# A change to a kernel

A Trainium2 kernel in raw Bass. Each change is traced through the code before it is run; then its result is given, and at the end why.

## The inputs

From the reference program:

~~~python
D_MODEL = 1024
BATCH = 1
SEQ = 512
DEPTH = 2
GRID_W = 64
CTX_LEN = 256
N_MOD = 9
FFN_DIM = 256 * ((8 * D_MODEL // 3 + 255) // 256)
SSD_P = 64
SSD_HEADS = D_MODEL // SSD_P
SSD_DI = SSD_HEADS * SSD_P
SSD_G = 2
SSD_N = 128
D_CONV = 5
CONV_CH = SSD_DI + 2 * SSD_G * SSD_N
CHUNK = 128
MLA_DN = 128
MLA_DR = 64
MLA_DV = 128
MLA_HEADS = D_MODEL // MLA_DV
MLA_Q_RANK = 3 * D_MODEL // 8
MLA_KV_RANK = D_MODEL // 4
GQA_HD = 64
GQA_HQ = D_MODEL // GQA_HD
GQA_HKV = GQA_HQ // 4
GQA_REP = GQA_HQ // GQA_HKV
WINDOW = 128
QBLK = 128
ROPE_BASE = 10000.0
EPS = 1e-6
N_EVEN = (DEPTH + 1) // 2
N_ODD = DEPTH // 2
_E0 = SSD_DI
_E1 = _E0 + CONV_CH
_E2 = _E1 + 2 * SSD_HEADS
_E3 = _E2 + MLA_Q_RANK
_E4 = _E3 + MLA_KV_RANK
E_SPLITS = [_E0, _E1, _E2, _E3, _E4]
E_IN = _E4 + MLA_DR
MIX_E = SSD_DI + MLA_HEADS * MLA_DV
O_SPLITS = [GQA_HQ * GQA_HD, GQA_HQ * GQA_HD + GQA_HKV * GQA_HD]
O_IN = GQA_HQ * GQA_HD + 2 * GQA_HKV * GQA_HD
F32 = jnp.float32
~~~

The reference program's inputs, by name, type and shape:

~~~text
x: float32 [1, 512, 1024]
c: float32 [1, 1024]
ctx: float32 [1, 256, 1024]
c_ctx: float32 [1024]
w_mod: float32 [2, 1024, 9216]
b_mod: float32 [2, 9216]
w_ff1_in: float32 [2, 1024, 5632]
w_ff1_out: float32 [2, 2816, 1024]
w_ff2_in: float32 [2, 1024, 5632]
w_ff2_out: float32 [2, 2816, 1024]
w_in_e: float32 [1, 1024, 3296]
conv_w: float32 [1, 5, 1536]
conv_b: float32 [1, 1536]
dt_bias: float32 [1, 2, 16]
a_log: float32 [1, 2, 16]
d_skip: float32 [1, 16]
ssd_norm: float32 [1, 1024]
mla_qa_norm: float32 [1, 384]
w_qb: float32 [1, 384, 1536]
mla_kv_norm: float32 [1, 256]
w_kvb: float32 [1, 256, 2048]
mla_qn_norm: float32 [1, 128]
mla_qr_norm: float32 [1, 64]
mla_kn_norm: float32 [1, 128]
mla_kr_norm: float32 [1, 64]
w_out_e: float32 [1, 2048, 1024]
w_in_o: float32 [1, 1024, 1536]
gqa_q_norm: float32 [1, 64]
gqa_k_norm: float32 [1, 64]
sink: float32 [1, 16]
w_out_o: float32 [1, 1024, 1024]
~~~

## The kernel

This version passes the check below. Parts that the changes do not touch are left out, as marked.

~~~python
from contextlib import ExitStack
import numpy as np
import concourse.bass as bass
from concourse import mybir
F32 = mybir.dt.float32
F32R = mybir.dt.float32r
ACT = mybir.ActivationFunctionType
ALU = mybir.AluOpType
AX = mybir.AxisListType.X
P = 128
D = 1024
DB = D // P
SEQ, CTX = 512, 256
T = SEQ + CTX
# ... lines 15 to 22 left out
MH, DN, DR, DV = 8, 128, 64, 128
QH, KVH, HD = 16, 4, 64
PART = (8, 8, 6)
RING = 4
SLOT = 8 * P
C_ID, C_ONE, C_BLK, C_UF, C_UB, C_TF, C_TB, C_MP, C_MN, C_SW, C_COS, C_SIN = (
# ... lines 29 to 31 left out
VA_MOD, VA_C, VA_CC, VA_N = 0, 72, 80, 88
VB_MOD, VB_SSD, VB_QA, VB_KV, VB_QN, VB_KN, VB_QR, VB_KR, VB_GQ, VB_GK, VB_CB, VB_N = (
    0, 72, 80, 83, 85, 86, 87, 88, 89, 90, 91, 103)
VC_N = 60
# ... lines 36 to 67 left out
        items.append(dict(kind="qa", i=i, start=i == 0, stop=i == 2, rope=False, t=T))
    for i in range(2):
        items.append(dict(kind="ckv", i=i, start=i == 0, stop=i == 1, rope=False, t=T))
    items.append(dict(kind="kr", i=0, start=True, stop=True, rope=True, t=T))
# ... lines 72 to 76 left out
        items.append(dict(kind="gk", i=i, start=True, stop=True, rope=True, t=T))
    for i in range(8):
        items.append(dict(kind="gq", i=i, start=True, stop=True, rope=True, t=SEQ))
# ... lines 80 to 86 left out
def build(nc, a, out):
# ... lines 88 to 90 left out
    with ExitStack() as ctx:
        def sb(name, cols):
            return ctx.enter_context(nc.sbuf_tensor(name, [P, cols], F32))
        def sem(name):
            return ctx.enter_context(nc.semaphore(name))
        ps = ctx.enter_context(nc.psum_tensor("ps", [P, 4096], F32))
        def pair(p, n=T):
            return ps[:, 1024 * p:1024 * p + n]
        def bank(b, c0=0, c1=512):
            return ps[:, 512 * b + c0:512 * b + c1]
        h_sb = sb("h_sb", DB * T)
        arena = -(-nc.sbuf_base // 32) * 32
        def at(name, first, cols, dt=F32):
            return nc.alloc_sbuf_tensor_at(name, [P, cols], dt, offset=arena + 4 * first)
        u_sb = at("u_sb", 0, 8 * T)
        big = at("big", 8 * T, 22 * T)
        mix = at("mix", 30 * T, 21 * T)
# ... lines 108 to 124 stand in the diff
        stat = sb("stat", 32)
        h = h_sb[:, :].rearrange("p (b t) -> p b t", t=T)
        u = u_sb[:, :].rearrange("p (b t) -> p b t", t=T)
        u_hi, u_lo, hid_hi, hid_lo, hid_f = (
            x[:, :].rearrange("p (b t) -> p b t", t=T) for x in (u_hi, u_lo, hid_hi, hid_lo, hid_f))
        def c_(at, n=P):
            return cst[:, at:at + n]
        ident, ones, blk64 = c_(C_ID), c_(C_ONE), c_(C_BLK)
# ... lines 133 to 172 left out
        dcb = dec[:, 192:384].rearrange("p (c h) -> p c h", c=NT)
        assert 4 * PADC + 5 * T <= 14848 and 15808 <= 21 * T
        const_in, x_in, rows_in = sem("const_in"), sem("x_in"), sem("rows_in")
        w_full = [sem(f"w_full{i}") for i in range(RING)]
        w_used = sem("w_used")
# ... lines 178 to 186 stand in the diff
        f_silu, f_prod, f_hi, f_lo = sem("f_silu"), sem("f_prod"), sem("f_hi"), sem("f_lo")
        o_res = sem("o_res")
        hn_sq, hn_raw, hn_ss, hn_ln, hn_rs, hn_n, hn_rp, hn_sin, hn_cos, hn_fin = (
            sem("hn_" + s) for s in ("sq", "raw", "ss", "ln", "rs", "n", "rp", "sin", "cos", "fin"))
        v_mm, v_done = sem("v_mm"), sem("v_done")
        at_sc, at_mk, at_m0, at_m1, at_nm, at_ex, at_sk, at_l, at_ri, at_pn, at_tr, at_pt, at_pv, at_o = (
            sem("at_" + s) for s in ("sc", "mk", "m0", "m1", "nm", "ex", "sk", "l", "ri", "pn", "tr", "pt", "pv", "o"))
        pj_ev = sem("pj_ev")
        cv_pad, cv_tap, cv_out, pad_zero = sem("cv_pad"), sem("cv_tap"), sem("cv_out"), sem("pad_zero")
        dt_abs, dt_exp, dt_ln, dt_dt, dt_da = (sem("dt_" + s) for s in ("abs", "exp", "ln", "dt", "da"))
        a_exp = sem("a_exp")
        tk_dt, tk_dtc, tk_x, tk_xc, tk_b, tk_bc = (sem("tk_" + s) for s in ("dt", "dtc", "x", "xc", "b", "bc"))
        dc_mm, dc_exp, dc_w = sem("dc_mm"), sem("dc_exp"), sem("dc_w")
        s_xw, s_mm, s_dec, s_st = sem("s_xw"), sem("s_mm"), sem("s_dec"), sem("s_st")
        g_mm, g_done = sem("g_mm"), sem("g_done")
        y_xdt, y_r, y_seg, y_exp, y_m, y_mm, y_out = (sem("y_" + s) for s in ("xdt", "r", "seg", "exp", "m", "mm", "out"))
        m_z, m_sq, m_ss, m_ln, m_rs, m_y = (sem("m_" + s) for s in ("z", "sq", "ss", "ln", "rs", "y"))
        out_t, out_c, out_st = sem("out_t"), sem("out_c"), sem("out_st")
        rk = lambda w: w.rearrange("(k p) n -> p k n", p=P)
        w_mod = [rk(a["w_mod"][l]) for l in range(2)]
# ... lines 207 to 213 left out
        class Filler:
            def __init__(self, sp):
                self.sp, self.n = sp, 0
            def put(self, parts, i=None, per=0, c=0):
                s = (self.n + c) % RING
                if i is None:
                    if self.n >= RING:
                        self.sp.wait_ge(w_used, self.n - RING + 1)
                else:
                    v = i * per + (self.n + c - RING + 1)
                    if not isinstance(v, int) or v > 0:
                        self.sp.wait_ge(w_used, v)
                for dst, src in parts(s):
                    self.sp.dma_start(dst, src).then_inc(w_full[s], 16)
                if i is None:
                    self.n += 1
        class Drainer:
            def __init__(self, eng):
                self.eng, self.n, self.landed = eng, 0, [0] * RING
            def get(self, i=None, per=0, c=0, parts=1):
                s = (self.n + c) % RING
                if i is None:
                    self.landed[s] += parts
                    self.n += 1
                    self.eng.wait_ge(w_full[s], 16 * self.landed[s])
                else:
                    self.eng.wait_ge(w_full[s], i * (16 * per // RING) + 16 * (self.landed[s] + c // RING + 1))
                return s
# ... lines 242 to 253 left out
        def block(w, k0, k, c0, m=P):
            return lambda s: [(slot(s, k, m), w[:, k0:k0 + k, bass.ds(c0, m)])]
        OUT = [(w_oute, 8, 8, T, 1, qn), (w_oute, 0, 8, T, 1, xs), (w_outo, 0, 8, SEQ, 4, go)]
        FF_NORM = [0, 2, 3, 5]
        FF_T = [T, T, T, SEQ]
        PARTS = range(len(PART))
        for i_f in range(4):
            for part in PARTS:
                OUT.append((w_ffo[i_f], sum(PART[:part]), PART[part], FF_T[i_f], FF_NORM[i_f], (i_f, part)))
        R_MLA, R_SSD, R_GQA = 0, 1, 2
        R_FF = lambda i_f, part: 3 + len(PART) * i_f + part
# ... lines 265 to 271 stand in the diff
                for dd in range(-RING, 0):
                    f.put(block(w, k0, nk, i * (RING * P) + dd * P), i, RING, dd)
            f.n += DB
        BASE, SPLIT = {}, {}
        n_ = m_ = 0
        def ff_names(i_f):
            return [x for part in PARTS for x in (("ffi", i_f, part), ("out", R_FF(i_f, part)))]
        for name, count in [(x, 0) for x in ff_names(0)] + [
# ... lines 280 to 282 left out
            BASE[name], SPLIT[name] = n_, m_
            if name[0] == "ffi":
                count = 2 * PART[name[2]]
                m_ += count
            if name[0] == "out":
# ... lines 288 to 297 stand in the diff
                dve.wait_ge(w_split_hi, i * per + (m + 1))
            b = (m % 2) * SLOT
            dve.tensor_tensor(w_lo[:, b:b + cols], ring[:, s * SLOT:s * SLOT + cols], w_hi[:, b:b + cols],
                              ALU.subtract).then_inc(w_split_lo, 1)
        def three_products(pe, p, m, k, hi, lo, t, start, stop):
            wh, wl = (w[:, (m % 2) * SLOT + P * k:(m % 2) * SLOT + P * k + P] for w in (w_hi, w_lo))
# ... lines 304 to 310 left out
        def bmod(g):
            v = va if g < 3 else vb
            return v[:, g % 3 * 24:g % 3 * 24 + 24].rearrange("p (q d) -> p q d", q=3)
        NORM_T = [T, T, T, T, T, SEQ]
        NORM_AFTER = [None, R_FF(0, 2), R_SSD, R_FF(1, 2), R_FF(2, 2), R_GQA]
        def h_ready(eng, n, d):
            if n == 0:
# ... lines 318 to 326 stand in the diff
                        act.wait_ge(n_ss, 8 * n + d - 1)
                act.activation(sqn[:, d % 2, :t], h[:, d, :t], ACT.Square).then_inc(n_sq, 1)
            act.wait_ge(n_ss, 8 * n + 8)
            if n == 0:
                act.wait_ge(eps_set, 1)
# ... lines 332 to 339 stand in the diff
            for d in range(DB):
                act.wait_ge(n_t, 8 * n + d + 1)
                src, dst = (hid_f[:, d % 2], u_hi[:, d]) if n in FF_NORM else (u[:, d], u[:, d])
                for t0, t1, s in SEGS:
                    if t0 < t:
                        x = act.activation(dst[:, t0:t1], src[:, t0:t1], ACT.Identity,
                                           bias=mod_group(n)[:, 0, d, s:s + 1])
                x.then_inc(n_u, 1)
        def pe_norm(pe, n):
            t = NORM_T[n]
            if n == 0:
                pe.wait_ge(const_in, 16)
            for d in range(DB):
                pe.wait_ge(n_sq, 8 * n + d + 1)
                for c0 in range(0, t, 512):
                    c1 = min(t, c0 + 512)
                    mm = pe.matmul(pair(3)[:, c0:c1], ones, sqn[:, d % 2, c0:c1], start=d == 0, stop=d == DB - 1)
# ... lines 357 to 364 stand in the diff
                    dst = hid_f[:, q % 2] if n in FF_NORM else u[:, q]
                    if n in FF_NORM and q >= 2:
                        dve.wait_ge(n_lo, 8 * FF_NORM.index(n) + q - 1)
                    for t0, t1, s in SEGS:
# ... lines 369 to 372 left out
                    x.then_inc(n_t, 1)
                d = q - 1
                if d >= 0 and n in FF_NORM:
                    dve.wait_ge(n_u, 8 * n + d + 1)
                    for t0, t1, s in SEGS:
                        if t0 < t:
                            x = dve.scalar_tensor_tensor(out=u_lo[:, d, t0:t1], in0=hid_f[:, d % 2, t0:t1],
# ... lines 380 to 445 stand in the diff
                for jj in range(2):
                    for up in range(2):
                        col = up * FFN + (sum(PART[:part]) + jj) * P
                        f.put(block(w_ffi[i_f], 0, 8, i * (2 * P) + col), i, 4, 2 * jj + up)
# ... lines 450 to 453 left out
        def pe_ffi(pe, dr, i_f, part):
            t, b, m = FF_T[i_f], FH[i_f, part], SPLIT["ffi", i_f, part]
            if part:
                pe.wait_ge(o_res, RES[R_FF(i_f, part - 1)] + DB)
            def body(i):
                for jj in range(2):
                    for up, sem_ in ((0, f_silu), (1, f_prod)):
# ... lines 461 to 471 left out
                        mm.then_inc(w_used, 1)
# ... lines 473 to 475 left out
            dr.passed(2 * PART[part])
        def act_ffi(act, ar, i_f, part):
            t, n, m, b = FF_T[i_f], BASE["ffi", i_f, part], SPLIT["ffi", i_f, part], FH[i_f, part]
            def body(i):
# ... lines 480 to 485 stand in the diff
                            act.wait_ge(w_used, v)
                        act_split(act, s, m + c, SLOT)
                    if not isinstance(i, int) or jj:
                        round_hidden(act, i * 2 + (jj - 1), 1 - jj, i * 2 + (b + jj), t)
                    act.wait_ge(w_used, i * 4 + (n + 2 * jj + 1))
# ... lines 491 to 495 left out
                    act.activation(hid_f[:, jj, :t], pair(jj, t), ACT.Silu).then_inc(f_silu, 1)
            body(0)
            with act.Fori(1, PART[part] // 2) as i:
                body(i)
            ar.passed(2 * PART[part])
        def round_hidden(act, j, q, done, t):
# ... lines 502 to 533 stand in the diff
                body(0)
# ... lines 535 to 540 stand in the diff
                s = ar.get()
                act.wait_ge(w_used, BASE["out", r] + d - 1)
# ... lines 543 to 550 stand in the diff
            for x in range(DB + 2):
                if x < DB:
                    dve_split(dve, dv.n % RING, SPLIT["out", r] + x, P * nk)
                    dv.n += 1
                if x == 0:
                    dve.wait_ge(w_used, b)
                    dve.wait_ge(f_silu, FH[i_f, part] + nk)
                    dve.tensor_tensor(hid_f[:, q, :t], hid_f[:, q, :t], pair(2 + q, t), ALU.mult).then_inc(f_prod, 1)
                if x == 1:
# ... lines 560 to 578 stand in the diff
                    if not isinstance(v, int) or v > 0:
                        pe.wait_ge(o_res, v)
                    if ff:
                        m = SPLIT["out", r] + dd
                        pe.wait_ge(w_split_lo, i * RING + (m + 1))
                    else:
                        s = dr.get(i, RING, dd)
                    for k in range(nk):
                        first, last = k == 0, k == nk - 1
                        if ff:
                            if first_round and dd == 0 and last:
                                pe.wait_ge(f_lo, FH[src] + nk)
                            mm = three_products(pe, dd % 2, m, k, hid_hi[:, k], hid_lo[:, k], t, first, last)
                            continue
                        for c0 in range(0, t, 512):
                            c1 = min(t, c0 + 512)
# ... lines 595 to 602 stand in the diff
        def dve_residual(dve, r, d):
            t, g = OUT[r][3:5]
            dve.wait_ge(w_used, BASE["out", r] + d + 1)
            for t0, t1, s in SEGS:
# ... lines 607 to 622 left out
        def item_chunk(it):
# ... lines 624 to 636 left out
            if kind == "qr":
                c0 = 2 * i * (DN + DR) + DN
                return lambda s: [(slot(s, 3)[:, :, 64 * e:64 * e + 64],
                                   w_qb[:, :, c0 + e * (DN + DR):c0 + e * (DN + DR) + 64]) for e in range(2)]
            c0 = HD * (8 * (i // 4) + i % 4)
# ... lines 642 to 645 left out
        def sync_items(f, m0, m1):
            for m in range(m0, m1):
                it = items[m]
                if it["kind"] == "kr":
                    src = w_ine[:, :, KR0:KR0 + DR]
                    s = f.n % RING
                    f.sp.wait_ge(w_used, f.n - RING + 1)
                    f.sp.dma_start(slot(s, 8)[:, :, 0:64], src).then_inc(w_full[s], 16)
# ... lines 654 to 656 left out
        def pe_items(pe, dr, m0, m1, norm_n):
            for q in range(m0, m1 + 2):
                if q < m1:
                    it = items[q]
                    nk, src = item_in(it)
# ... lines 662 to 678 left out
                    mm.then_inc(w_used, 1)
# ... lines 680 to 691 left out
                if m0 <= m < m1 and items[m]["rope"]:
# ... lines 693 to 696 left out
                    pe.matmul(bank(6), c_(C_SW), dst_of(it)[:, 0:SEQ], start=True, stop=True).then_inc(hn_rp, 1)
        def act_items(act, m0, m1, base):
            for q in range(m0, m1 + 1):
                if q < m1:
                    it = items[q]
                    t = it["t"]
                    act.wait_ge(w_used, base + q - m0 + 1)
                    if q >= 2:
                        act.wait_ge(hn_ss, q - 1)
                    act.activation(sqh[:, q % 2, :t], pair(q % 2, t), ACT.Square).then_inc(hn_sq, 1)
# ... lines 707 to 722 left out
        def dve_items(dve, m0, m1):
            for m in range(m0, m1):
# ... lines 725 to 734 left out
                if it["rope"]:
# ... lines 736 to 738 left out
                    dve.tensor_tensor(tmp, cst[:, C_SIN:C_SIN + SEQ], bank(6), ALU.mult).then_inc(hn_sin, 1)
# ... lines 740 to 742 left out
                    dve.tensor_tensor(d, d, tmp, ALU.add).then_inc(hn_fin, 1)
        def sync_v(f, which):
            for half in range(2):
                if which == "e":
                    src = w_kvb.rearrange("p k (h n) -> p k h n", n=DN + DV)[:, :, 4 * half:4 * half + 4, DN:DN + DV]
# ... lines 748 to 751 left out
        def pe_v(pe, dr, which):
            nk, m, src = (2, 512, ckv) if which == "e" else (8, P, u)
            off = 0 if which == "e" else 12
            for half in range(2):
                s = dr.get(parts=2 if which == "e" else 1)
                for n in range(NT):
# ... lines 758 to 765 left out
                    mm.then_inc(w_used if n == NT - 1 else v_mm, 1)
        def dve_v(dve, which):
            m, dst, base = (512, vt, BASE["v_e"]) if which == "e" else (P, gv, BASE["v_o"])
            off = 0 if which == "e" else 10
            for half in range(2):
                for n in range(NT):
                    if n < NT - 1:
                        dve.wait_ge(v_mm, off + 5 * half + n + 1)
                    else:
                        dve.wait_ge(w_used, base + half + 1)
                    dve.tensor_copy(dst[:, n, m * half:m * half + m], bank((half * NT + n) % 4, 0, m)).then_inc(v_done, 1)
        units = []
        for hh in range(MH):
            e = 64 * (hh % 2)
            for qt in range(NT):
# ... lines 781 to 783 left out
                at = 0
# ... lines 785 to 847 left out
        def act_attend(act, u0, u1):
            for q in range(u0, u1 + 2):
# ... lines 850 to 861 left out
                if u0 <= i:
# ... lines 863 to 866 left out
                    act.copy(probT[:, i % 2, :n], pair(2, n)).then_inc(at_pt, 1)
        def dve_attend(dve, u0, u1):
            for q in range(u0, u1 + 3):
                if q < u1:
# ... lines 871 to 873 left out
                    for c0, mk in x["masks"]:
                        dve.tensor_tensor(s[:, c0:c0 + P], mk, s[:, c0:c0 + P], ALU.add).then_inc(at_mk, 1)
# ... lines 876 to 888 left out
                if u0 <= i < u1:
# ... lines 890 to 892 left out
                    if x["sink"] is not None:
                        dve.wait_ge(at_sk, x["nsink"] + 1)
                        dve.tensor_tensor(ls, ls, stat[:, 12 + i % 4:13 + i % 4], ALU.add).then_inc(at_l, 1)
# ... lines 896 to 902 left out
                if u0 <= i < u1:
                    x = units[i]
                    dve.wait_ge(at_pv, i + 1)
                    dve.tensor_copy(x["out"], bank(6 + i % 2)[x["o"]:x["o"] + x["m"], 0:P]).then_inc(at_o, 1)
# ... lines 907 to 936 left out
        def act_proj(act):
            b = BASE["proj"]
            for q in range(len(PJ) + 1):
                if q < len(PJ):
                    kind, i = PJ[q]
                    act.wait_ge(w_used, b + q + 1)
                    if kind == "dt":
                        act.activation(dtw[:, 0, :], pair(0)[0:32, :], ACT.Identity, bias=dtb).then_inc(pj_ev, 1)
                    elif kind == "c":
# ... lines 946 to 949 left out
                        act.copy(pad[:, i % 2, 2:2 + SEQ], pair(q % 4)[:, 0:SEQ]).then_inc(cv_pad, 1)
                        act.copy(pad[:, i % 2, 4 + SEQ:4 + T], pair(q % 4)[:, SEQ:T]).then_inc(pj_ev, 1)
                    else:
                        act.activation(z[:, i, :], pair(q % 4), ACT.Silu).then_inc(pj_ev, 1)
                if q >= 2 and PJ[q - 1][0] == "c":
# ... lines 955 to 959 left out
                    act.activation(dst[:, SEQ:T], cv[:, i % 2, 2 + SEQ:2 + T], ACT.Silu, bias=bias).then_inc(cv_out, 1)
# ... lines 961 to 967 left out
        def dve_proj(dve):
# ... lines 969 to 977 left out
            for i in range(12):
# ... lines 979 to 983 left out
                for tap in range(5):
                    w = vc[:, 12 * tap + i:12 * tap + i + 1]
                    if tap:
                        dve.wait_ge(cv_tap, 5 * i + tap)
                        dve.scalar_tensor_tensor(out=y, in0=pad[:, i % 2, tap:tap + n], scalar=w, in1=y,
                                                 op0=ALU.mult, op1=ALU.add).then_inc(cv_tap, 1)
# ... lines 990 to 992 left out
            dve.scalar_tensor_tensor(out=dtw[:, 3, :], in0=dtw[:, 0, :], scalar=0.0, in1=dtw[:, 2, :],
                                     op0=ALU.max, op1=ALU.add).then_inc(dt_dt, 1)
# ... lines 995 to 1020 left out
        def dve_turn(dve):
            dve.wait_ge(tk_dt, 1)
            dve.tensor_copy(mix[:, 14848:15232], bank(0, 0, 384)).then_inc(tk_dtc, 1)
            for c in range(NT):
                dve.wait_ge(tk_x, c + 1)
                dve.tensor_copy(xtok[:, c, :], pair(1 + c % 2, 1024)).then_inc(tk_xc, 1)
            for c2 in range(3):
                dve.wait_ge(tk_b, c2 + 1)
                dve.tensor_copy(big[:, 20 * T + 512 * c2:20 * T + 512 * c2 + 512], bank(6 + c2 % 2)).then_inc(tk_bc, 1)
# ... lines 1030 to 1033 left out
        def pe_decay(pe):
# ... lines 1035 to 1037 left out
            pe.matmul(bank(0, 192, 384), ones, dtk[:, 1, :, :], start=True, stop=True).then_inc(dc_mm, 1)
        def act_decay(act):
            act.wait_ge(dc_mm, 1)
            act.activation(dec[:, 0:384], bank(0, 0, 384), ACT.Exp).then_inc(dc_exp, 1)
        STEPS = [(g, dr_, k) for g in range(2) for k in range(5) for dr_ in range(2)]
        def head_bc(v, n):
            return v.rearrange("p (h o) -> p h o", o=1).broadcast_to([P, v.shape[-1], n])
        def pool_states(pool, g):
            for q in range(10 * g, 10 * g + 10):
                _, dr_, k = STEPS[q]
# ... lines 1048 to 1058 left out
        def pe_states(pe, g):
            for q in range(10 * g, 10 * g + 10):
                _, dr_, k = STEPS[q]
# ... lines 1062 to 1071 left out
        def dve_states(dve, g):
            ndec = 8 * g
            for q in range(10 * g, 10 * g + 10):
                _, dr_, k = STEPS[q]
                c = ORDER[dr_][k]
                s = st[:, dr_, k, :]
                if k == 0:
                    dve.wait_ge(s_mm, q + 1)
                    dve.tensor_copy(s, bank(6 + q % 2)).then_inc(s_st, 1)
# ... lines 1081 to 1089 left out
                dve.tensor_tensor(s, s, bank(6 + q % 2), ALU.add).then_inc(s_st, 1)
# ... lines 1091 to 1102 left out
        def dve_gram(dve, g):
            for c in range(NT):
                dve.wait_ge(g_mm, NT * g + c + 1)
                for dr_, tri in ((0, C_TF), (1, C_TB)):
                    dve.tensor_tensor(gg[:, c, dr_, :], c_(tri), bank(6 + c % 2, 0, P), ALU.mult).then_inc(g_done, 1)
        YU = [(g, c, hf) for g in range(2) for c in range(NT) for hf in range(2)]
        def pool_y(pool, g):
            for v in range(12 * g, 12 * g + 12):
                _, c, hf = YU[v]
# ... lines 1112 to 1129 left out
        def pe_y(pe, g):
            for v in range(12 * g, 12 * g + 13):
                if v < 12 * g + 12:
# ... lines 1133 to 1142 left out
                    pe.matmul(bank(b + 2), ones, rr[:, v % 2, 1, :], start=True, stop=True).then_inc(y_seg, 1)
                w = v - 1
                if w >= 12 * g:
                    _, c, hf = YU[w]
# ... lines 1147 to 1152 left out
                    for pp in range(2):
                        for eo in range(2):
                            i = 2 * pp + eo
                            at = bank(6 + w % 2)[64 * eo:64 * eo + 64, P * pp:P * pp + P]
# ... lines 1157 to 1173 left out
        def dve_y(dve, g):
            for v in range(12 * g, 12 * g + 13):
                if v < 12 * g + 12:
                    _, c, hf = YU[v]
# ... lines 1178 to 1191 left out
                if w >= 12 * g:
                    _, c, hf = YU[w]
# ... lines 1194 to 1205 left out
        def act_merge(act):
# ... lines 1207 to 1212 left out
            for g in range(2):
# ... lines 1214 to 1216 left out
                act.activation(rsn, pair(2 + g), ACT.Ln, bias=eps, scale=1.0 / 512).then_inc(m_ln, 1)
# ... lines 1218 to 1245 left out
        def dve_ff(dve, dv, i_f):
            for part in PARTS:
                dve_ffi(dve, dv, i_f, part)
                dve_out_ff(dve, dv, R_FF(i_f, part))
        block_ = ctx.enter_context(nc.Block())
# ... lines 1251 to 1256 stand in the diff
                (rows[VA_MOD:VA_MOD + 72, 0, :], flat(a["b_mod"])[0]),
                (rows[VA_C:VA_C + 8, 0, :], flat(a["c"])[0]),
                (rows[VA_CC:VA_CC + 8, 0, :], a["c_ctx"].rearrange("(n p) -> n p", p=P)),
                (rows[VB_MOD:VB_MOD + 72, 1, :], flat(a["b_mod"])[1]),
                (rows[VB_SSD:VB_SSD + 8, 1, :], flat(a["ssd_norm"])[0]),
# ... lines 1262 to 1280 left out
            ]:
                sp.dma_start(dst, src, allow_slow_non_contiguous=True).then_inc(rows_in, 16)
            for n in range(NT):
                src = a["x"][0, P * n:P * n + P, :] if n < 4 else a["ctx"][0, P * (n - 4):P * (n - 3), :]
                sp.dma_start(xin[:, n, :], src).then_inc(x_in, 16)
# ... lines 1286 to 1299 left out
            for n in range(SEQ // P):
                sp.wait_ge(out_c, 2 * n + 2)
                sp.dma_start(out[P * n:P * n + P, :], xin[:, n, :]).then_inc(out_st, 16)
            sp.wait_ge(out_st, 16 * (SEQ // P))
        @block_.tensor
        def _(pe):
            dr = Drainer(pe)
            pe.wait_ge(const_in, 16)
# ... lines 1308 to 1310 left out
            mm.then_inc(vec_t, 1)
            pe.wait_ge(x_in, 16 * NT)
            for d in range(DB):
                if d >= 2:
                    pe.wait_ge(h_loaded, d - 1)
                for n in range(NT):
                    mm = pe.transpose(pair(d % 2)[:, P * n:P * n + P], xin[:, n, P * d:P * d + P], ident)
# ... lines 1318 to 1326 stand in the diff
            pe_v(pe, dr, "e")
            pe.wait_ge(v_done, 12)
            pe.wait_ge(hn_fin, ropes_to(n_even))
            pe.wait_ge(hn_n, norms_to(n_even))
            pe_attend(pe, 0, n_mla)
# ... lines 1332 to 1355 left out
            for n in range(SEQ // P):
                if n >= 2:
                    pe.wait_ge(out_c, 2 * (n - 1))
                for d in range(DB):
                    if n == 0:
                        pe.wait_ge(o_res, RES[R_FF(3, 2)] + d + 1)
                    mm = pe.transpose(pair(2 + n % 2, 1024)[:, P * d:P * d + P], h[:, d, P * n:P * n + P], ident)
# ... lines 1363 to 1378 stand in the diff
            ar.passed_v(2)
            ar.passed(DB + 21 + DB)
            act_items(act, 0, n_even, BASE["even"])
            act_attend(act, 0, n_mla)
            act_proj(act)
            act_decay(act)
            act_y(act, 0)
# ... lines 1386 to 1392 stand in the diff
            ar.passed_v(1)
# ... lines 1394 to 1400 stand in the diff
                act.wait_ge(w_used, n_)
                act.copy(xin[:, n, 0:512], pair(2 + n % 2, 1024)[:, 0:512]).then_inc(out_c, 1)
                act.copy(xin[:, n, 512:1024], pair(2 + n % 2, 1024)[:, 512:1024]).then_inc(out_c, 1)
# ... lines 1404 to 1422 stand in the diff
            dve_ff(dve, dv, 0)
            dve_norm(dve, 1)
            dve_items(dve, 0, n_even)
            dve_v(dve, "e")
# ... lines 1427 to 1444 left out
            dve_attend(dve, n_mla, len(units))
            dv.n = BASE["out", R_GQA]
            dve_out(dve, R_GQA)
            dve_norm(dve, 5)
# ... lines 1449 to 1462 stand in the diff
          "w_in_o", "gqa_q_norm", "gqa_k_norm", "sink", "w_out_o"]
def kernel(**inputs):
    import concourse.bacc as bacc
    from concourse.bass_utils import run_bass_kernel_spmd
# ... lines 1467 to 1478 left out
~~~

## The check

Each version is built for the chip and then run in the instruction-level simulator with its race detector on. The run must end, and the outputs must be finite and agree with the reference within bounds. A version can fail by a data race, a semaphore race, a deadlock, NaN or inf, wrong values, a read of memory that it has not written, or a refusal by the build. The simulator fills memory that was never written with NaN and refuses most reads of bytes that still belong to an earlier tile.

## Change 1, to the kernel above

~~~diff
--- before.py
+++ after.py
@@ -108,17 +108,16 @@
         u_hi, u_lo = at("u_hi", 0, 8 * T, F32R), at("u_lo", 8 * T, 8 * T, F32R)
         hid_hi, hid_lo = at("hid_hi", 16 * T, PART[0] * T, F32R), at("hid_lo", 24 * T, PART[0] * T, F32R)
         hid_f = at("hid_f", 32 * T, 2 * T)
-        m_in = [at(f"m_in{i}", x * T, 2 * D) for i, x in enumerate((20, 34))]
-        m_hi = [at(f"m_hi{i}", x * T, 2 * D, F32R) for i, x in enumerate((20, 34))]
-        m_sum, m_lo = at("m_sum", 37 * T, 6 * D), at("m_lo", 37 * T, 6 * D, F32R)
+        m_first = at("m_first", 20 * T, 8 * D)
+        m_in = at("m_in", 34 * T, 2 * D)
+        m_sum = at("m_sum", 37 * T, 6 * D)
         w_hi, w_lo = (at(n, 51 * T - 4 * SLOT + 2 * SLOT * i, 2 * SLOT, F32R) for i, n in enumerate(("w_hi", "w_lo")))
         sb("stretch", (arena - nc.sbuf_base) // 4 + 51 * T)
         ring = sb("ring", RING * SLOT)
-        ones_r = ctx.enter_context(nc.sbuf_tensor("ones_r", [P, 2], F32R))
         cst = sb("cst", C_ALL)
         va, vb, vc = sb("va", VA_N), sb("vb", VB_N), sb("vc", VC_N)
         mod = sb("mod", 6 * 48)
-        sc = sb("sc", 16)
+        sc, ct = sb("sc", 16), sb("ct", 16)
         small = sb("small", 64)
         dskip = sb("dskip", 8)
         sink = sb("sink", QH)
@@ -178,9 +177,10 @@
         eps_set = sem("eps_set")
         vec_t, vec_done, sc_done = sem("vec_t"), sem("vec_done"), sem("sc_done")
         xt_done, h_loaded = sem("xt_done"), sem("h_loaded")
+        c_in = sem("c_in")
         m_full = [sem("m_full0"), sem("m_full1")]
-        m_used, m_split_hi, m_split_lo, m_mm = sem("m_used"), sem("m_split_hi"), sem("m_split_lo"), sem("m_mm")
-        ones_set, mod_raw, mod_done = sem("ones_set"), sem("mod_raw"), sem("mod_done")
+        m_came = [sem(f"m_came{i}") for i in range(8)]
+        m_used, m_mm, mod_raw, mod_done = sem("m_used"), sem("m_mm"), sem("mod_raw"), sem("mod_done")
         n_sq, n_ss, n_ln, n_rs, n_t, n_u = (sem("n_" + s) for s in ("sq", "ss", "ln", "rs", "t", "u"))
         n_lo = sem("n_lo")
         w_split_hi, w_split_lo = sem("w_split_hi"), sem("w_split_lo")
@@ -265,7 +265,19 @@
         RUN = ([R_FF(0, x) for x in PARTS] + [R_MLA, R_SSD] + [R_FF(1, x) for x in PARTS]
                + [R_FF(2, x) for x in PARTS] + [R_GQA] + [R_FF(3, x) for x in PARTS])
         RES = {r: DB * i for i, r in enumerate(RUN)}
-        MODS = {(0, 0): 1, (0, 1): 2, (1, 0): 3, (2, 0): 4, (2, 1): 5}
+        MODS = {(0, 0): [(0, 2), (1, 1), (1, 0)], (0, 1): [(1, 2), (2, 1), (2, 0)], (0, 2): [(2, 2)],
+                (1, 0): [(3, 1), (3, 0), (3, 2)], (1, 1): [(4, 1), (4, 0), (4, 2)],
+                (2, 0): [(5, 1), (5, 0), (5, 2)]}
+        JOBS = [(0, 1), (0, 0)] + [x for key in sorted(MODS) for x in MODS[key]]
+        JOB = {x: i for i, x in enumerate(JOBS)}
+        PIECES, n_first = {}, 16
+        n_piece = n_first
+        for key in sorted(MODS):
+            PIECES[key] = []
+            for k in range(DB):
+                for slot_, x in enumerate(MODS[key]):
+                    PIECES[key].append((n_piece, x, k, slot_))
+                    n_piece += 1
         def sync_out(f, r):
             w, k0, nk = OUT[r][:3]
             with f.sp.Fori(1, DB // RING + 1) as i:
@@ -288,10 +300,17 @@
                 count = DB
                 m_ += 0 if name[1] < 3 else DB
             n_ += count
+        CHUNK = {}
+        for name in BASE:
+            if name[0] == "ffi":
+                CHUNK |= {SPLIT[name] + c: BASE[name] + c for c in range(2 * PART[name[2]])}
+            elif name[0] == "out" and name[1] >= 3:
+                CHUNK |= {SPLIT[name] + c: BASE[name] + c for c in range(DB)}
         FH = {(i_f, part): FB * i_f + sum(PART[:part]) for i_f in range(4) for part in PARTS}
         def act_split(act, s, m, cols, i=None, per=0):
             act.copy(w_hi[:, (m % 2) * SLOT:(m % 2) * SLOT + cols], ring[:, s * SLOT:s * SLOT + cols]).then_inc(w_split_hi, 1)
         def dve_split(dve, s, m, cols, i=None, per=0):
+            s = CHUNK[m] % RING
             if i is None:
                 dve.wait_ge(w_split_hi, m + 1)
             else:
@@ -318,9 +337,11 @@
                 eng.wait_ge(h_loaded, d + 1)
             else:
                 eng.wait_ge(o_res, RES[NORM_AFTER[n]] + d + 1)
-        def act_rstd(act, n):
+        def act_rstd(act, n, ar=None):
             t = NORM_T[n]
             for d in range(DB):
+                if ar is not None and d >= DB - 2:
+                    act_early(act, ar, FF_NORM.index(n), d - DB + 2)
                 h_ready(act, n, d)
                 if n or d >= 2:
                     if 8 * n + d - 1 > 0:
@@ -332,8 +353,8 @@
             act.activation(rsn[:, :t], pair(3, t), ACT.Ln, bias=eps, scale=1.0 / D).then_inc(n_ln, 1)
             act.wait_ge(n_ln, n + 1)
             act.activation(rsn[:, :t], rsn[:, :t], ACT.Exp, scale=-0.5).then_inc(n_rs, 1)
-        def act_norm(act, n):
-            act_rstd(act, n)
+        def act_norm(act, n, ar=None):
+            act_rstd(act, n, ar)
             act_shift(act, n)
         def act_shift(act, n):
             t = NORM_T[n]
@@ -357,8 +378,11 @@
                 mm.then_inc(n_ss, 1)
         def dve_norm(dve, n):
             t = NORM_T[n]
+            if n in FF_NORM:
+                for c in range(2):
+                    dve_early(dve, FF_NORM.index(n), c)
             dve.wait_ge(n_rs, n + 1)
-            dve.wait_ge(mod_done, n + 1)
+            dve.wait_ge(mod_done, max(JOB[n, 0], JOB[n, 1]) + 1)
             for q in range(DB + 1):
                 if q < DB:
                     h_ready(dve, n, q)
@@ -380,66 +404,67 @@
                                                          scalar=mod_group(n)[:, 0, d, s:s + 1],
                                                          in1=u_hi[:, d, t0:t1], op0=ALU.add, op1=ALU.subtract)
                     x.then_inc(n_lo, 1)
-        def pool_mod(pool, g):
-            if g in (1, 3, 4):
-                pool.wait_ge(n_t, 8 * ({1: 0, 3: 2, 4: 3}[g] + 1))
-            for k in range(DB):
-                for q in range(3):
-                    n = 24 * g + 3 * k + q
-                    if n % 24 >= 2:
-                        pool.wait_ge(m_used, n - 1)
-                    elif g > 0:
-                        pool.wait_ge(m_mm, 3 * g)
-                    pool.dma_start(m_in[g > 0][:, D * (n % 2):D * (n % 2) + D],
-                                   w_mod[g // 3][:, k, (g % 3 * 3 + q) * D:(g % 3 * 3 + q + 1) * D]).then_inc(m_full[n % 2], 16)
-        def dve_mod_sum(dve, g, k, q):
-            n = 24 * g + 3 * k + q
-            if n == 0:
-                dve.wait_ge(sc_done, 1)
-            if k:
-                dve.wait_ge(m_used, n - 2)
-            elif g:
-                dve.wait_ge(m_mm, 3 * g)
-            dve.wait_ge(m_full[n % 2], 16 * (n // 2 + 1))
-            w = m_in[g > 0][:, D * (n % 2):D * (n % 2) + D]
+        def mod_src(x, k):
+            g, q = x
+            return w_mod[g // 3][:, k, (g % 3 * 3 + q) * D:(g % 3 * 3 + q + 1) * D]
+        def pool_mod_first(pool):
+            for n in range(n_first):
+                if n >= 8:
+                    pool.wait_ge(m_used, n - 7)
+                pool.dma_start(m_first[:, D * (n % 8):D * (n % 8) + D],
+                               mod_src(JOBS[n // DB], n % DB)).then_inc(m_came[n % 8], 16)
+        def pool_mod(pool, i_f, part):
+            if part == 0:
+                pool.wait_ge(n_t, 8 * (FF_NORM[i_f] + 1))
+            for n, x, k, _ in PIECES[i_f, part]:
+                if n >= n_first + 2:
+                    pool.wait_ge(m_used, n - 1)
+                pool.dma_start(m_in[:, D * (n % 2):D * (n % 2) + D], mod_src(x, k)).then_inc(m_full[n % 2], 16)
+        def m_add(dve, w, k, slot_):
             for s in range(2):
-                at_, by = m_sum[:, D * (2 * q + s):D * (2 * q + s) + D], sc[:, 2 * k + s:2 * k + s + 1]
+                at_, by = m_sum[:, D * (2 * slot_ + s):D * (2 * slot_ + s) + D], sc[:, 2 * k + s:2 * k + s + 1]
                 if k:
                     x = dve.scalar_tensor_tensor(out=at_, in0=w, scalar=by, in1=at_, op0=ALU.mult, op1=ALU.add)
                 else:
                     x = dve.tensor_scalar(at_, w, by, None, ALU.mult)
             x.then_inc(m_used, 1)
-        def act_mod_hi(act, g, q):
-            if q == 0:
-                act.wait_ge(m_used, 24 * g + 24)
-            else:
-                act.wait_ge(m_mm, 3 * g + q)
-            act.copy(m_hi[g > 0][:, :], m_sum[:, 2 * D * q:2 * D * q + 2 * D]).then_inc(m_split_hi, 1)
-        def dve_mod_lo(dve, g, q):
-            dve.wait_ge(m_split_hi, 3 * g + q + 1)
-            dve.tensor_tensor(m_lo[:, 2 * D * q:2 * D * q + 2 * D], m_sum[:, 2 * D * q:2 * D * q + 2 * D],
-                              m_hi[g > 0][:, :], ALU.subtract).then_inc(m_split_lo, 1)
-        def pe_mod(pe, g, q):
-            pe.wait_ge(m_split_lo, 3 * g + q + 1)
+        def dve_mod_first(dve, job):
+            for k in range(DB):
+                n = DB * job + k
+                if n == 0:
+                    dve.wait_ge(sc_done, 1)
+                if k:
+                    dve.wait_ge(m_used, n)
+                dve.wait_ge(m_came[n % 8], 16 * (n // 8 + 1))
+                m_add(dve, m_first[:, D * (n % 8):D * (n % 8) + D], k, job)
+        def dve_mod_piece(dve, n, x, k, slot_, first, jobs):
+            if k:
+                dve.wait_ge(m_used, n - jobs + 1)
+            elif first:
+                dve.wait_ge(m_mm, first)
+            dve.wait_ge(m_full[n % 2], 16 * ((n - n_first) // 2 + 1))
+            m_add(dve, m_in[:, D * (n % 2):D * (n % 2) + D], k, slot_)
+        def pe_mod(pe, x, slot_, used):
+            pe.wait_ge(m_used, used)
+            q = x[1]
             for d in range(DB):
                 for s in range(2):
-                    at_ = bank(4, 2 * (16 * q + 2 * d + s), 2 * (16 * q + 2 * d + s) + 2)
-                    c0 = D * s + P * d
-                    pe.matmul(at_, m_hi[g > 0][:, c0:c0 + P], ones_r[:, :], start=True, stop=False)
-                    mm = pe.matmul(at_, m_lo[:, 2 * D * q + c0:2 * D * q + c0 + P], ones_r[:, :], start=False, stop=True)
+                    c0 = 16 * q + 2 * d + s
+                    mm = pe.matmul(bank(4 + slot_, c0, c0 + 1), m_sum[:, D * (2 * slot_ + s) + P * d:D * (2 * slot_ + s) + P * d + P],
+                                   ones[:, 0:1], start=True, stop=True)
             mm.then_inc(m_mm, 1)
-        def dve_mod(dve, g):
-            dve.wait_ge(m_mm, 3 * g + 3)
-            raw = bank(4, 0, 96).rearrange("p (q d s o) -> p q d s o", q=3, d=8, s=2)
+        def dve_mod(dve, x, slot_):
+            g, q = x
+            dve.wait_ge(m_mm, JOB[x] + 1)
+            raw = bank(4 + slot_, 16 * q, 16 * q + 16).rearrange("p (d s) -> p d s", s=2)
             m = mod_group(g)
-            for q in range(3):
-                for s in range(2):
-                    x = dve.scalar_tensor_tensor(out=m[:, q, :, s], in0=raw[:, q, :, s, 0],
-                                                 scalar=1.0 if q == 1 else 0.0, in1=bmod(g)[:, q, :],
-                                                 op0=ALU.add, op1=ALU.add)
-            x.then_inc(mod_raw, 1)
-            dve.wait_ge(mod_raw, g + 1)
-            dve.tensor_scalar(m[:, 2, :, :], m[:, 2, :, :], 1.0 if g % 3 == 1 else 0.5, None,
+            for s in range(2):
+                y = dve.scalar_tensor_tensor(out=m[:, q, :, s], in0=raw[:, :, s],
+                                             scalar=1.0 if q == 1 else 0.0, in1=bmod(g)[:, q, :],
+                                             op0=ALU.add, op1=ALU.add)
+            y.then_inc(mod_raw, 1)
+            dve.wait_ge(mod_raw, JOB[x] + 1)
+            dve.tensor_scalar(m[:, q, :, :], m[:, q, :, :], 0.5 if q == 2 and g % 3 != 1 else 1.0, None,
                               ALU.mult).then_inc(mod_done, 1)
         def sync_ffi(f, i_f, part):
             def body(i):
@@ -480,6 +505,8 @@
                 for jj in range(2):
                     for up in range(2):
                         c = 2 * jj + up
+                        if not part and isinstance(i, int) and not i and not jj:
+                            continue
                         s = ar.get(i, 4, c)
                         v = i * 4 + (n + c - 1)
                         if not isinstance(v, int) or v > 0:
@@ -502,32 +529,40 @@
             act.wait_ge(f_prod, done)
             dst = hid_hi[:, j:j + 1, :t] if isinstance(j, int) else hid_hi[:, bass.ds(j, 1), :t]
             act.copy(dst, hid_f[:, q:q + 1, :t]).then_inc(f_hi, 1)
+        def mods_used(i_f, part):
+            return PIECES[i_f, part][-1][0] + 1
         def dve_ffi(dve, dv, i_f, part):
-            mods = MODS.get((i_f, part))
+            pieces = PIECES.get((i_f, part))
             t, n, m, b = FF_T[i_f], BASE["ffi", i_f, part], SPLIT["ffi", i_f, part], FH[i_f, part]
+            rounds = PART[part]
+            def mods(i, jj, spot):
+                if pieces is None:
+                    return
+                u = (2 * i + jj) * 3 + spot
+                per = -(-len(pieces) // (3 * rounds))
+                jobs = len(MODS[i_f, part])
+                for piece in pieces[per * u:per * u + per]:
+                    dve_mod_piece(dve, *piece, JOB[MODS[i_f, part][0]], jobs)
             def body(i):
                 for jj in range(2):
-                    s = (dv.n + 2 * jj) % RING
-                    dve_split(dve, s, m + 2 * jj, SLOT, i, 4)
+                    if part or not isinstance(i, int) or i or jj:
+                        dve_split(dve, 0, m + 2 * jj, SLOT, i, 4)
                     j = i * 2 + (jj - 1)
                     if not isinstance(j, int) or j >= 0:
                         dve.wait_ge(w_used, i * 4 + (n + 2 * jj))
                         dve.wait_ge(f_silu, i * 2 + (b + jj))
                         q = 1 - jj
                         dve.tensor_tensor(hid_f[:, q, :t], hid_f[:, q, :t], pair(2 + q, t), ALU.mult).then_inc(f_prod, 1)
-                    if mods is not None:
-                        dve_mod_sum(dve, mods, 2 * i + jj, 0)
-                    s = (dv.n + 2 * jj + 1) % RING
-                    dve_split(dve, s, m + 2 * jj + 1, SLOT, i, 4)
-                    if mods is not None:
-                        dve_mod_sum(dve, mods, 2 * i + jj, 1)
+                    mods(i, jj, 0)
+                    if part or not isinstance(i, int) or i or jj:
+                        dve_split(dve, 0, m + 2 * jj + 1, SLOT, i, 4)
+                    mods(i, jj, 1)
                     if not isinstance(j, int) or j >= 0:
                         dve.wait_ge(f_hi, i * 2 + (b + jj))
                         d = (lambda x: x[:, j:j + 1, :t] if isinstance(j, int) else x[:, bass.ds(j, 1), :t])
                         dve.tensor_tensor(d(hid_lo), hid_f[:, q:q + 1, :t], d(hid_hi), ALU.subtract).then_inc(f_lo, 1)
-                    if mods is not None:
-                        dve_mod_sum(dve, mods, 2 * i + jj, 2)
-            if mods is not None:
+                    mods(i, jj, 2)
+            if pieces is not None:
                 for i in range(PART[part] // 2):
                     body(i)
             else:
@@ -535,6 +570,14 @@
                 with dve.Fori(1, PART[part] // 2) as i:
                     body(i)
             dv.n += 2 * PART[part]
+        def act_early(act, ar, i_f, c):
+            n = BASE["ffi", i_f, 0]
+            s = ar.get(0, 4, c)
+            if n + c > 1:
+                act.wait_ge(w_used, n + c - 1)
+            act_split(act, s, SPLIT["ffi", i_f, 0] + c, SLOT)
+        def dve_early(dve, i_f, c):
+            dve_split(dve, 0, SPLIT["ffi", i_f, 0] + c, SLOT)
         def act_out_ff(act, ar, r):
             w, k0, nk, t, g, (i_f, part) = OUT[r]
             for d in range(DB):
@@ -543,8 +586,6 @@
                 act_split(act, s, SPLIT["out", r] + d, P * nk)
                 if d == 1:
                     round_hidden(act, nk - 1, (nk - 1) % 2, FH[i_f, part] + nk, t)
-                if (i_f, part) in MODS and 1 <= d <= 3:
-                    act_mod_hi(act, MODS[i_f, part], d - 1)
         def dve_out_ff(dve, dv, r):
             w, k0, nk, t, g, (i_f, part) = OUT[r]
             b, q = BASE["out", r], (nk - 1) % 2
@@ -560,19 +601,22 @@
                     dve.wait_ge(f_hi, FH[i_f, part] + nk)
                     dve.tensor_tensor(hid_lo[:, nk - 1, :t], hid_f[:, q, :t], hid_hi[:, nk - 1, :t],
                                       ALU.subtract).then_inc(f_lo, 1)
+                jobs = MODS.get((i_f, part), [])
+                if jobs and x == 2:
+                    dve_mod(dve, jobs[0], 0)
+                    dve.wait_ge(mod_done, JOB[jobs[0]] + 1)
                 if x >= 2:
                     dve_residual(dve, r, x - 2)
-                if (i_f, part) in MODS:
-                    if 1 <= x <= 3:
-                        dve_mod_lo(dve, MODS[i_f, part], x - 1)
-                    if x == 6:
-                        dve_mod(dve, MODS[i_f, part])
+                if x == 6:
+                    for slot_, job in enumerate(jobs):
+                        if slot_:
+                            dve_mod(dve, job, slot_)
         def pe_out(pe, dr, r):
             w, k0, nk, t, g, src = OUT[r]
             ff = r >= 3
             if ff:
                 pe.wait_ge(f_lo, FH[src] + nk - 1)
-            mods = MODS.get(src) if ff else None
+            mods = MODS.get(src, []) if ff else []
             def body(i, first_round):
                 for dd in range(RING):
                     v = i * RING + (RES[r] + dd - 1)
@@ -595,8 +639,8 @@
                             mm = pe.matmul(pair(dd % 2)[:, c0:c1], slot(s, nk)[:, k, :],
                                            src[:, k, c0:c1], start=first, stop=last)
                     mm.then_inc(w_used, 1)
-                    if mods is not None and 2 <= i * RING + dd <= 4:
-                        pe_mod(pe, mods, i * RING + dd - 2)
+                    if i * RING + dd < len(mods):
+                        pe_mod(pe, mods[i * RING + dd], i * RING + dd, mods_used(*src))
             for i in range(DB // RING):
                 body(i, i == 0)
             dr.passed(DB)
@@ -1251,6 +1295,9 @@
         @block_.sync
         def _(sp):
             f = Filler(sp)
+            for i, src in enumerate((a["c"][0], a["c_ctx"])):
+                sp.dma_start(ct[:, 8 * i:8 * i + 8], src.rearrange("(k p) -> p k", p=P),
+                             allow_slow_non_contiguous=True).then_inc(c_in, 16)
             sp.dma_start(cst[:, :], a["shape_constants"]).then_inc(const_in, 16)
             flat = lambda x: x.rearrange("l (n p) -> l n p", p=P)
             for dst, src in [
@@ -1318,9 +1365,8 @@
                 mm.then_inc(xt_done, 1)
             pe.wait_ge(vec_done, 3)
             pe_norm(pe, 0)
-            pe.wait_ge(ones_set, 1)
-            for q in range(3):
-                pe_mod(pe, 0, q)
+            for job in range(2):
+                pe_mod(pe, JOBS[job], job, DB * (job + 1))
             pe_ff(pe, dr, 0)
             pe_norm(pe, 1)
             pe_items(pe, dr, 0, n_even, 1)
@@ -1363,16 +1409,17 @@
                 mm.then_inc(out_t, 1)
         @block_.scalar
         def _(act):
-            act.wait_ge(vec_done, 1)
+            act.wait_ge(c_in, 32)
             act.activation(sc[:, :].rearrange("p (k s) -> p s k", s=2),
-                           va[:, VA_C:VA_C + 16].rearrange("p (s k) -> p s k", s=2), ACT.Silu).then_inc(sc_done, 1)
+                           ct[:, :].rearrange("p (s k) -> p s k", s=2), ACT.Silu).then_inc(sc_done, 1)
             ar = Drainer(act)
-            act.wait_ge(const_in, 16)
-            act.copy(ones_r[:, :], ones[:, 0:2]).then_inc(ones_set, 1)
-            act_rstd(act, 0)
-            for q in range(3):
-                act_mod_hi(act, 0, q)
-            act_shift(act, 0)
+            act.wait_ge(vec_t, 1)
+            for n, (v, rn) in enumerate(((va, VA_N), (vb, VB_N), (vc, VC_N))):
+                act.copy(v[:, :], bank(7)[:, P * n:P * n + rn]).then_inc(vec_done, 1)
+            for d in range(DB):
+                act.wait_ge(xt_done, d + 1)
+                act.copy(h[:, d, :], pair(d % 2)).then_inc(h_loaded, 1)
+            act_norm(act, 0, ar)
             act_ff(act, ar, 0)
             act_norm(act, 1)
             ar.passed_items(0, n_even)
@@ -1386,7 +1433,7 @@
             act_y(act, 1)
             act_merge(act)
             for i_f in (1, 2):
-                act_norm(act, FF_NORM[i_f])
+                act_norm(act, FF_NORM[i_f], ar)
                 act_ff(act, ar, i_f)
             act_norm(act, 4)
             ar.passed_items(n_even, len(items))
@@ -1394,7 +1441,7 @@
             ar.passed(DB)
             act_items(act, n_even, len(items), BASE["odd"])
             act_attend(act, n_mla, len(units))
-            act_norm(act, 5)
+            act_norm(act, 5, ar)
             act_ff(act, ar, 3)
             for n in range(SEQ // P):
                 act.wait_ge(out_t, n + 1)
@@ -1404,19 +1451,11 @@
         @block_.vector
         def _(dve):
             dve.memset(eps, EPS).then_inc(eps_set, 1)
-            dve.wait_ge(vec_t, 1)
-            for n, (v, rn) in enumerate(((va, VA_N), (vb, VB_N), (vc, VC_N))):
-                dve.tensor_copy(v[:, :], bank(7)[:, P * n:P * n + rn]).then_inc(vec_done, 1)
-            for d in range(DB):
-                dve.wait_ge(xt_done, d + 1)
-                dve.tensor_copy(h[:, d, :], pair(d % 2)).then_inc(h_loaded, 1)
+            for job in range(2):
+                dve_mod_first(dve, job)
             dve.wait_ge(vec_done, 3)
-            for k in range(DB):
-                for q in range(3):
-                    dve_mod_sum(dve, 0, k, q)
-            for q in range(3):
-                dve_mod_lo(dve, 0, q)
-            dve_mod(dve, 0)
+            for job in range(2):
+                dve_mod(dve, JOBS[job], job)
             dv = Drainer(dve)
             dv.n = BASE["ffi", 0, 0]
             dve_norm(dve, 0)
@@ -1449,14 +1488,15 @@
             dve_ff(dve, dv, 3)
         @block_.gpsimd
         def _(pool):
-            for g in range(3):
-                pool_mod(pool, g)
+            pool_mod_first(pool)
+            for part in PARTS:
+                pool_mod(pool, 0, part)
             for g in range(2):
                 pool_states(pool, g)
                 pool_y(pool, g)
             pool_merge(pool)
-            for g in range(3, 6):
-                pool_mod(pool, g)
+            for i_f, part in ((1, 0), (1, 1), (2, 0)):
+                pool_mod(pool, i_f, part)
 INPUTS = ["x", "c", "ctx", "c_ctx", "w_mod", "b_mod", "w_ff1_in", "w_ff1_out", "w_ff2_in", "w_ff2_out",
           "w_in_e", "conv_w", "conv_b", "dt_bias", "a_log", "d_skip", "ssd_norm", "mla_qa_norm", "w_qb",
           "mla_kv_norm", "w_kvb", "mla_qn_norm", "mla_qr_norm", "mla_kn_norm", "mla_kr_norm", "w_out_e",
~~~

### Trace

1. Hunks in order.
 - Buffers: `m_first` (20T, 8D), one `m_in` (34T, 2D) and fp32 `m_sum` (37T, 6D) replace `m_hi`, `m_lo` and the two-part `m_in`. `ones_r` goes and `ct` comes.
 - Semaphores: `c_in` and eight `m_came` come; `m_split_hi`, `m_split_lo` and `ones_set` go.
 - `MODS`, `JOBS`, `JOB`, `PIECES` cut modulation into 18 (group, q) jobs of 8 pieces.
 - `CHUNK` gives the ring slot for `dve_split`.
 - `act_early`/`dve_early` move the first two splits of every FF into its norm.
 - Pool loads, DVE sums, `pe_mod` (banks 4, 5, 6) and `dve_mod` go per job.
 - `dve_ffi`, `act_ffi`, `dve_out_ff`, `pe_out` are adapted.
 - Sync loads `ct`. ACT takes over the `vec_done` and `h_loaded` copies. The DVE and pool preambles are rewritten.

2. Space. T=768, D=1024. `m_first` covers floats 15360..23552 (to 30.67T), `m_in` 26112..28160, `m_sum` 28416..34560, and `w_hi` starts at 39168-4096=35072. These four are disjoint. `m_first` lies in `hid_hi`/`hid_lo`, below `hid_f` (32T). The declared sizes grow by 14 floats per partition, and the semaphore count grows by six.

3. First pieces. n=0..7 load unguarded; n=8 waits `m_used` 1 and n=15 waits 8, so each slot has been consumed. Slot n%8 has its own `m_came`, waited at 16 and then 32, so no partial counts mix. DVE job 0, k=0 waits `sc_done`; k=1 waits `m_used` 1, and k=7 of job 1 waits 15. Job 1, k=0 writes slot 1 of `m_sum` from scratch. Is `hid_hi` written while `m_first` is being read? PE waits `m_used` 16 before job 1, DVE waits `m_mm` 2, and FF 0 comes after that.

4. Could DVE now write `m_sum`, or pool write `m_first`, over `xin` or `rows`? Formerly the sums followed `h_loaded` and `vec_done`; now they start at once. The places of `xin`, `rows`, `sqn` and `rsn` are in left-out lines. The old pool load at 20T was also unguarded, but it only reached 22.67T. This remains open and cannot be closed from print.

5. `ct`: two DMAs of +16 each and a wait for 32, the full sum. The destination is [128,8] and the source `(k p) -> p k` matches `sc`'s pairing by k. ACT's `sc_done` frees DVE. All bytes are written before the Silu.

6. ACT copies. `vec_t` orders bank 7; PE writes pair 3 only after `vec_done` 3. For `h`, PE d=2 waits `h_loaded` 1 before reusing pair 0, and d=7 waits 6. ACT's Square passes `h_ready`, so its own write is waited for. The DVE read of `va` waits `vec_done` 3. No cycle appears: ACT needs `vec_t` and `xt_done`, and neither needs DVE now.

7. Piece numbers. Key (0,0) has 24 pieces, 16..39; (0,1) 40..63; (0,2) 64..71; (1,0) 72..95; (1,1) 96..119; (2,0) 120..143. In `dve_ffi` PART 8 gives 24 spots with per=1; part 2 has 18 spots for 8 pieces. All are summed before the out stage. The first trip, n=16, has k=0 and waits `m_mm` 2, then `m_full[0]` 16. n=19 has k=1 and waits `m_used` 17, which piece 16 supplied. Middle n=40 waits `m_mm` 5, all earlier jobs. Last n=143 waits `m_used` 141 and `m_full[1]` 16*64, which is right. Pool n waits `m_used` n-1, so one load per semaphore is in flight. `n_t` waits of 8, 24 and 32 place the loads after norms 0, 2 and 3.

8. `pe_mod` operands: fp32 stationary [128,128] and moving `ones[:, 0:1]`, output one column per partition; both sides are fp32. Each column is start and stop alone, so clearing the bank's written-bits destroys no sum. The count is `mods_used` = last piece + 1, e.g. 40. `dve_mod` reads 16q..16q+15 as (d, s), matching the column 16q+2d+s, with one PSUM input and in1 in SBUF.

9. Bank collisions, since FF uses pairs 2 and 3 (banks 4..7). `pe_out` starts after `f_lo` FH+nk-1, so pair 2's last product has been read before bank 4. q is 1 for nk=8 and nk=6, so the last product reads banks 6 and 7. PE waits `f_lo` FH+nk within chunk 0, before slot 2 writes bank 6 after chunk 2. DVE reads bank 4 at x=2 after the job's `m_mm`, while PE then writes banks 5 and 6. Banks 5 and 6 are read at x=6, and the next `pe_ffi` waits for all eight `o_res`. The Trainium skill's PSUM page makes any two engines in one bank and quadrant collide; these waits separate them.

10. Are gates ready before residuals? (0,2) is job 2, finished at x=2 with `mod_done` 3 waited. (1,2) is job 5 and (2,2) job 8, both at slot 0. (3,2), job 11, is covered by the later wait for 13; (4,2) by 16. (5,2), job 17, gives `mod_done` 18, yet norm 5 waits only 17. Does R_FF(3,0) read it too early? Many DVE instructions and round trips through `n_t`/`n_u` lie between, and VectorE is strict FIFO, so a wait on a later DVE result covers it. Norm waits: n=1 waits 5, n=2 waits 8, n=5 waits 17; each is reached earlier. The 0.5 factor stays for q=2 except g%3=1.

11. Early splits. `ar` is passed at norms 0, 2, 3 and 5, exactly FF_NORM, and `act_ffi` skips c=0,1 only for part 0, i=0, jj=0, as DVE does. `ar.get(0, 4, c)` leaves n alone, and `w_full` waits equal the old ones. `CHUNK[m] % RING` equals the slot; Fori advances by 4, so it stays constant. `w_lo` follows `w_split_hi`, which follows the `w_used` wait.

12. Can the early wait deadlock? c=0 needs `w_used` n-1 and c=1 needs n. PE's chunk 7 needs `o_res` of residual 6, which DVE does before its norm. Sync's load needs only n+c-3. None of these needs this ACT split.

13. Does early c=0 overwrite something live? It waits `w_used` n-1, so in norms 2 and 5 chunk 7 of R_SSD or R_GQA may still read `xs` or `go` while ACT writes `w_hi` at 45.67T (m=68, half 0), in `mix`. Their places are left out. `big[:, 20 * T ...]` holds the token copies, which would fit `xs` below it in `big`, but that is not proven. For norm 3 the earlier chunk is an FF one using the other half of `w_hi`, and n-1 is the correct double-buffer bound.

14. Weighing. No printed line gives a failure. The riskiest new accesses are ACT's early `w_hi` write against chunk 7 of the out projection, and the early `m_first`/`m_sum` writes against `xin` and `rows`. Both hinge on unseen placement; either would be a data race. The piece and bank protocol closes on `dve.wait_ge(m_mm, first)` and `mods_used`. For `w_hi`, `act.wait_ge(w_used, n + c - 1)` closes the FF case. The forecast is a pass, with a data race as the main alternative.

Verdict before the run: it passes the check (chance of passing: 76 in 100).

### Result

The version passed the check. It also gave the right result on a Trainium2 chip.

## Why change 1 passed

A near version failed with a data race:

~~~text
RaceCondition: Single-core race (core 0)
READ(mod) without proper synchronization with prior op WRITE(mod) which is DVE instruction #157, but this READ is only synchronized with DVE instructions through #156.
Prior Instruction I-17740 : DVE TensorScalarPtr wait:S[mod_raw]>=3 out=[dt.float32@mod_set+32:[[288, 128], [1, 16]]] in=[dt.float32@mod_set+32:[[288, 128], [1, 16]], 0.5] op0=AluOpType.mult reverse0=False op1=AluOpType.bypass reverse1=False apply_transpose=False is_tensor_scalar_addr=False is_scalar_tensor_tensor=False is_tensor_tensor_scan=False negate_second_output=False  update:S[mod_done]++1
[cut]
~~~

From that version to this one:

~~~diff
--- before.py
+++ after.py
@@ -605,4 +605,5 @@
                 if jobs and x == 2:
                     dve_mod(dve, jobs[0], 0)
+                    dve.wait_ge(mod_done, JOB[jobs[0]] + 1)
                 if x >= 2:
                     dve_residual(dve, r, x - 2)
~~~

The place most easily broken is gate (0,2). Before the change, group 0 was complete, gate included, before norm 0. Now `MODS` puts (0,2) first in key (0,0), so `dve_mod(dve, jobs[0], 0)` runs at x == 2. On the same engine, `dve_residual(dve, r, x - 2)` follows at once and uses that gate.

`dve.wait_ge(mod_done, JOB[jobs[0]] + 1)` stands between them; for job 2 it waits for 3. The near version lacks exactly this line. Its message names the write I-17740 as a DVE TensorScalarPtr waiting `S[mod_raw]>=3`, at `mod_set+32` with 16 elements. That is `JOB[x] + 1` for job 2 and the q = 2 columns of group 0. The message does not print the reader; it is likely the first residual.

The message, together with the DVE wait that mends it, shows that the checker wants a semaphore even between two DVE instructions. The Trainium skill's VectorE page states the same rule: the DRAIN does not make a same-engine read-after-write safe, and its measurements show stale reads without a semaphore.

The later slots, finished at x == 6, hold values for later norms and later residuals; for example job 11 is covered by the wait for 13 in key (1,1). The old kernel protected the gate with the norm's wait `mod_done, n + 1` after the whole group.

The trace in hindsight. The forecast was right. Step 10 decided it: "with `mod_done` 3 waited" is the line the near version lacks, though step 14 ranked other places as riskier.

Step 12 is false: "chunk 7 needs `o_res` of residual 6". The wait is RES + 6, which residuals 0 to 5 supply, so it needs residual 5. The absence of a deadlock still holds.

Step 13 is false too where it says that chunk 7 of R_SSD or R_GQA may still read while ACT writes `w_hi`, and so is step 14 where it makes that depend on unseen placement. `act_early` runs at d = 6, after ACT has passed the d = 5 wait for `n_ss` 8n+4. PE supplies that count from norm n, whose matmuls come after chunk 7 and complete in order, so chunk 7 is finished wherever `xs` and `go` lie.

Step 4 rested on left-out placements of `xin` and `rows`. The pass settles it for the simulator's race detector, and the right chip result found no harm in that run.

To carry over. When a computed parameter is moved from a setup phase to just before its first use on VectorE, check for a wait on the semaphore of its last write between the two, since program order on that engine does not make the read safe.
